# A change to a kernel

A Trainium2 kernel in raw Bass. Each change is traced through the code before it is run; then its result is given, and at the end why.

## The inputs

From the reference program:

~~~python
D_MODEL = 2048
BATCH = 1
SEQ = 256
DEPTH = 1
CHUNK = 64
QBLOCK = 128
EPS = 1e-6
MLA_HEADS = 8
MLA_NOPE = 128
MLA_ROPE = 64
MLA_V = 128
MLA_QK = MLA_NOPE + MLA_ROPE
Q_LORA = 512
KV_LORA = 256
ROPE_THETA = 10000.0
DSA_HEADS = 8
DSA_HD = 128
IDX_HEADS = 16
IDX_HD = 64
DSA_TOPK = 256
REL_BUCKETS = 32
REL_MAX_DIST = 128
PEER_HEADS = 8
PEER_NKEYS = 128
PEER_EXPERTS = PEER_NKEYS * PEER_NKEYS
PEER_DKEY = 256
PEER_TOPK = 16
MIX_WIDTH = MLA_HEADS * MLA_V + DSA_HEADS * DSA_HD
IN_SPLITS = (Q_LORA, KV_LORA, MLA_ROPE,
             DSA_HEADS * DSA_HD, DSA_HEADS * DSA_HD, DSA_HEADS * DSA_HD,
             IDX_HEADS * IDX_HD, IDX_HD, IDX_HEADS)
IN_WIDTH = sum(IN_SPLITS)
IN_OFFSETS = tuple(int(o) for o in np.cumsum(IN_SPLITS)[:-1])
kernel_name = "hybrid_mla_dsa_peer_block"
_drawn_inputs = setup_inputs
def setup_inputs(seed: int = 0) -> dict:
    key = jax.random.key(seed)
    ks = jax.random.split(key, 20)
    f32 = jnp.float32
    def nrm(k, shape, scale):
        return jax.random.normal(k, shape, f32) * scale
    def gain(k, shape):
        return 1.0 + 0.01 * jax.random.normal(k, shape, f32)
    return {
        "x": nrm(ks[0], (BATCH, SEQ, D_MODEL), 1.0),
        "g_attn": gain(ks[1], (DEPTH, D_MODEL)),
        "w_in": nrm(ks[2], (DEPTH, D_MODEL, IN_WIDTH), D_MODEL ** -0.5),
        "g_cq": gain(ks[3], (DEPTH, Q_LORA)),
        "g_ckv": gain(ks[4], (DEPTH, KV_LORA)),
        "w_uq": nrm(ks[5], (DEPTH, Q_LORA, MLA_HEADS * MLA_QK), Q_LORA ** -0.5),
        "w_ukv": nrm(ks[6], (DEPTH, KV_LORA, MLA_HEADS * (MLA_NOPE + MLA_V)), KV_LORA ** -0.5),
        "g_mla_q": gain(ks[7], (DEPTH, MLA_QK)),
        "g_mla_k": gain(ks[8], (DEPTH, MLA_QK)),
        "g_dsa_q": gain(ks[9], (DEPTH, DSA_HD)),
        "g_dsa_k": gain(ks[10], (DEPTH, DSA_HD)),
        "rel_bias": nrm(ks[11], (REL_BUCKETS, DSA_HEADS), 0.5),
        "w_o": nrm(ks[12], (DEPTH, MIX_WIDTH, D_MODEL), MIX_WIDTH ** -0.5),
        "g_ffn": gain(ks[13], (DEPTH, D_MODEL)),
        "w_pq": nrm(ks[14], (DEPTH, D_MODEL, PEER_HEADS * PEER_DKEY), D_MODEL ** -0.5),
        "sub_keys": nrm(ks[15], (DEPTH, PEER_HEADS, 2, PEER_NKEYS, PEER_DKEY // 2), (PEER_DKEY // 2) ** -0.5),
        "u_tab": nrm(ks[16], (DEPTH, PEER_EXPERTS, D_MODEL), D_MODEL ** -0.5),
        "v_tab": nrm(ks[17], (DEPTH, PEER_EXPERTS, D_MODEL), PEER_HEADS ** -0.5),
    }
def setup_inputs(seed=0):
    import zlib
    import numpy as np
    out = dict(_drawn_inputs(seed))
    spreads = {}
    factors = {'g_cq': 8.0,
     'g_ckv': 7.848,
     'g_mla_q': 8.0,
     'g_mla_k': 8.0,
     'g_dsa_q': 41.918,
     'g_dsa_k': 42.111,
     'g_ffn': 24.16,
     'rel_bias': 6.302}
    for name, (base, spread) in spreads.items():
        noise = np.random.default_rng([zlib.crc32(name.encode()), seed]).standard_normal(out[name].shape)
        drawn = base * np.exp(spread * noise) if base else spread * noise
        out[name] = __import__('jax').numpy.asarray(drawn.astype(out[name].dtype))
    for name, factor in factors.items():
        out[name] = (out[name] * factor).astype(out[name].dtype)
    return out
~~~

## The kernel

This version passes the check below. Parts that the changes do not touch are left out, as marked.

~~~python
import math
from contextlib import ExitStack
import concourse.bass as bass
import numpy as np
from concourse import mybir
def build_block(nc, io):
    F32 = mybir.dt.float32
    F32R = mybir.dt.float32r
    U32 = mybir.dt.uint32
    ALU = mybir.AluOpType
    ACT = mybir.ActivationFunctionType
    AX = mybir.AxisListType.X
    ds = bass.ds
    P = 128
    SEQ, D = io["x"].shape
    TT = SEQ // P
    KD = D // P
    IN_W = io["w_in"].shape[1]
    QL, CKV, ROPE = 512, 256, 64
    NH, NOPE, HD = 8, 128, 128
# ... lines 21 to 23 left out
    TOPK, NKEY = 16, 128
# ... lines 25 to 34 left out
    UNIT = 1024
    SKEW = 16
    PIECE = UNIT // 2
    NRAW, NPART = 4, 4
    N_IN = -(-IN_W // 512)
    LAST_W = IN_W - 512 * (N_IN - 1)
    U_IN, U_WO, U_PQ = 8 * N_IN, 8 * (D // 512), 2 * 16
    NX = 4
    XW = D // NX
    B_IN = 0
    B_WO = B_IN + U_IN
    B_PQ = B_WO + U_WO
    B_U = B_PQ + U_PQ
    SHARE = 4
    N_SP = P - P // SHARE
    N_DN = SEQ - N_SP
    NRING, NROW = 4, 5
    N_PICK = NH * TOPK
    N_OWN = N_PICK * N_SP // P
    N_TURN = N_PICK - N_OWN
# ... lines 55 to 57 left out
    with ExitStack() as ctx:
        def sb(name, shape, dt=F32):
            return ctx.enter_context(nc.sbuf_tensor(name, shape, dt))
        def sem(name):
            return ctx.enter_context(nc.semaphore(name))
        with ExitStack() as split_ctx:
            def split_sb(name, shape):
                return split_ctx.enter_context(nc.sbuf_tensor(name, shape, F32R))
            hT_hi = split_sb("hT_hi", [P, KD, SEQ])
            hT_lo = split_sb("hT_lo", [P, KD, SEQ])
            whi = [split_sb(f"w_hi{i}", [P, PIECE]) for i in range(NPART)]
            wlo = [split_sb(f"w_lo{i}", [P, PIECE]) for i in range(NPART)]
        late = sb("late", [P, 2 * KD * SEQ + 2 * NPART * PIECE])
        acts = sb("acts", [P, NKEY * SEQ])
        raw_all = sb("raw", [P, NRAW * UNIT])
        raw = [raw_all[:, UNIT * i:UNIT * i + UNIT] for i in range(NRAW)]
        ident = sb("ident", [P, P])
# ... lines 75 to 79 left out
        early = sb("early", [P, 1536])
        stat = sb("stat", [P, 288])
        junk = sb("junk", [P, 192], mybir.dt.bfloat16)
        ps = ctx.enter_context(nc.psum_tensor("ps", [P, 8, 512], F32))
# ... lines 84 to 94 left out
        def region(at, n):
            return acts[:, at:at + n]
# ... lines 97 to 127 left out
        x2 = [region(A_X2 + D * b, D) for b in range(TT)]
        x2n = [region(D * b, D) for b in range(TT)]
        A_QR = TT * D
        qr = region(A_QR, 16 * SEQ).rearrange("p (c t) -> p c t", c=16)
        A_SUBK = A_X2 + TT * D
        subk = region(A_SUBK, 16 * NKEY).rearrange("p (c n) -> p c n", c=16)
        A_HF = NKEY * N_DN
        A_HS = A_HF + KD * N_DN
        A_ACC = A_HS + 2 * D
        A_ROW = A_ACC + D
        assert A_ROW + D <= NKEY * SEQ
        hF = region(A_HF, KD * N_DN).rearrange("p (k t) -> p k t", k=KD)
        hs = [region(A_HS + D * i, D) for i in range(2)]
        acc = region(A_ACC, D)
        acc_copy = region(A_HF, D)
        lent = hs[1]
        lenders, helpers = [slice(i, P, SHARE) for i in range(SHARE - 1)], slice(SHARE - 1, P, SHARE)
        row = [region(A_ROW, D)] + [late[:, (2 + i) * D:(3 + i) * D] for i in range(4)]
        ring = [raw_all[:, 2 * UNIT * i:2 * UNIT * i + 2 * UNIT] for i in range(2)] + [late[:, 2 * UNIT * i:2 * UNIT * i + 2 * UNIT] for i in range(2)]
        idx = sel[:, 0:N_PICK].bitcast(U32)
        w_sp = sel[:, N_PICK:2 * N_PICK]
# ... lines 149 to 166 stand in the diff
        o_rest = [acts[0:P, 26 * N_DN:26 * N_DN + D], acts[0:N_DN - P, 26 * N_DN + D:26 * N_DN + 2 * D]]
        outT = region(52 * N_DN, KD * N_DN).rearrange("p (k t) -> p k t", k=KD)
        assert 2 * D <= 26 * N_DN
        ss_x, rs_x = stat[:, 0:2], stat[:, 2:4]
        ss_c, rs_c = stat[:, 4:8], stat[:, 8:12]
# ... lines 172 to 179 left out
        raw_ready = [sem(f"raw_ready{i}") for i in range(NRAW)]
        hi_done, lo_done, piece_used = sem("hi_done"), sem("lo_done"), sem("piece_used")
# ... lines 182 to 185 left out
        x_back, subk_in, x2_done, x2_stored, x2_back = sem("x_back"), sem("subk_in"), sem("x2_done"), sem("x2_stored"), sem("x2_back")
# ... lines 187 to 194 left out
        qr_done, score_mm, score_done = sem("qr_done"), sem("score_mm"), sem("score_done")
        head_step, slot_ready, cexp_done, slot_done = sem("head_step"), sem("slot_ready"), sem("cexp_done"), sem("slot_done")
        slotT_mm, slotT_done, ones_set, applied = sem("slotT_mm"), sem("slotT_done"), sem("ones_set"), sem("applied")
# ... lines 198 to 200 left out
        unit_used, row_used = sem("unit_used"), sem("row_used")
        hF_done, gain_row_in, hs_ready, idx_ready = sem("hF_done"), sem("gain_row_in"), sem("hs_ready"), sem("idx_ready")
        hs_in, idx_in, gsp_in, mask_set, acc_set, turn_kept = sem("hs_in"), sem("idx_in"), sem("gsp_in"), sem("mask_set"), sem("acc_set"), sem("turn_kept")
        lent_in, acc_sum = sem("lent_in"), sem("acc_sum")
        gsp_ready, a_done, w_ready, acc_in = sem("gsp_ready"), sem("a_done"), sem("w_ready"), sem("acc_in")
# ... lines 206 to 233 left out
        for b, slot_no in ((0, 26), (1, 28)):
# ... lines 235 to 246 left out
        SELECT_AT = 38
# ... lines 248 to 260 left out
        def side_bank(x):
            return 4 + x % 4
        NT = 6
        def norm_bank(k):
# ... lines 265 to 270 stand in the diff
            return FIRST_G + 2 * g
        def pair_bank(p):
            return (p + 4) % 8
        block = ctx.enter_context(nc.Block())
        def width(n):
            return LAST_W if isinstance(n, int) and n == N_IN - 1 else 512
        @block.sync
        def _(sp):
            def load(u, j, src):
                if not (isinstance(u, int) and u < NRAW):
                    sp.wait_ge(lo_done, u * 2 - 2 * (NRAW - 1))
                dst = raw[j % NRAW][:, 0:src.free_size()]
                if len(src.shape) == 3:
                    dst = dst.rearrange("p (k n) -> p k n", k=src.shape[1])
                sp.dma_start(dst, src).then_inc(raw_ready[j % NRAW], 16)
            win = io["w_in"].rearrange("(k p) n -> p k n", p=P)
            for n in range(8):
                k = slice(2 * n, 2 * n + 2)
# ... lines 289 to 292 left out
            sp.dma_start(ident[:, :], io["ident"]).then_inc(const_in, 16)
# ... lines 294 to 340 left out
            for n in range(4):
                sp.wait_ge(out_ready, 4 * n + 4)
                cols = slice(n * 512, n * 512 + 512)
# ... lines 344 to 349 left out
        def _(pool):
            pool.dma_start(acts[0:32, A_BIAS:A_BIAS + 512], io["bucket_hot"]).then_inc(hot_in, 16)
            pool.dma_start(acts[0:32, A_BIAS + 512:A_BIAS + 520], io["rel_bias"]).then_inc(hot_in, 16)
            pool.dma_start(iota[:, :], io["iota"]).then_inc(mask_in, 16)
            pool.dma_start(early[:, 1280:1408], io["rope_tab"]).then_inc(mask_in, 16)
            pool.dma_start(early[:, 512:1024], io["chunk_mask"]).then_inc(mask_in, 16)
            pool.dma_start(early[:, 1408:1536], io["rope_gain"].to_broadcast([P, 128])).then_inc(mask_in, 16)
            x_cols, x_rows = acts[:, 0:TT * D].rearrange("p (b d) -> p b d", b=TT), io["x"].rearrange("(b p) d -> p b d", p=P)
            for n in range(NX):
                pool.wait_ge(piece_used, 2 * n + 2)
                cols = slice(n * XW, n * XW + XW)
                pool.dma_start(x_cols[:, :, cols], x_rows[:, :, cols]).then_inc(x_in[n], 16)
            for i in range(6):
                pool.wait_ge(piece_used, 10 + 4 * i)
# ... lines 364 to 366 left out
            pool.wait_ge(piece_used, 48)
            pool.dma_start(io["bias_scratch"], acts[0:8, A_VEC:A_VEC + 512].unsqueeze(1).to_broadcast([8, SKEW, 512])).then_inc(vec_out, 16)
            pool.wait_ge(vec_out, 16)
            for b in range(TT):
                for p in range(0, P, SKEW):
                    first = SEQ - 1 - b * P - p
                    src = bass.AP(io["bias_scratch"].tensor, first, [[511, SKEW], [512 * SKEW, NH], [1, SEQ]])
                    pool.dma_start(bias[b][p:p + SKEW], src).then_inc(bias_in, 16)
            pool.wait_ge(logit_mm, 8)
            pool.dma_start(acts[:, A_X2:A_X2 + TT * D].rearrange("p (b d) -> p b d", b=TT), io["x"].rearrange("(b p) d -> p b d", p=P)).then_inc(x_back, 16)
            pool.wait_ge(ylo_done, 8)
            pool.dma_start(subk, io["sub_keys"]).then_inc(subk_in, 16)
            pool.dma_start(row[0], io["g_row"].to_broadcast([P, D])).then_inc(gain_row_in, 16)
            pool.wait_ge(x2_done, 16)
# ... lines 381 to 425 stand in the diff
        def _(act):
            links = [0]
            def link(*ins):
                for i in ins:
# ... lines 430 to 432 left out
            def split_hi(u, j, w=PIECE):
                act.wait_ge(raw_ready[j % NRAW], (u - j % NRAW) * (16 // NRAW) + 16)
                for half in range(2):
                    if not (isinstance(u, int) and 2 * u + half < NPART):
                        act.wait_ge(piece_used, u * 2 + (half + 1 - NPART))
                    nc.scalar.activation(whi[(2 * j + half) % NPART][:, 0:w], raw[j % NRAW][:, half * w:half * w + w], ACT.Copy).then_inc(hi_done, 1)
            def norm_square(nth, xs, junk_to, b, n):
# ... lines 440 to 443 left out
                cols = slice(n * XW, n * XW + XW)
                nc.scalar.activation(junk_to[b][:, cols], xs[b][:, cols], ACT.Square, accum_out=ss_part[:, b, n:n + 1]).then_inc(x_sq, 1)
            def norm_root(nth):
                act.wait_ge(x_sum, nth + 1)
                nc.scalar.activation(rs_x, ss_x, ACT.Sqrt, bias=eps[:, :], scale=1.0 / D).then_inc(x_root, 1)
# ... lines 449 to 472 left out
            def exps(j):
                S = P * (JOBS[j][2] + 1)
# ... lines 475 to 480 left out
            def probT_out(j):
                S = P * (JOBS[j][2] + 1)
# ... lines 483 to 507 left out
            for s in range(SLOTS):
# ... lines 509 to 548 left out
                for c in range(2 * (s - 1 - DOTS_AT), 2 * (s - 1 - DOTS_AT) + 2):
                    if 0 <= c < DOTS:
                        S = P * (c // (IH // 2) + 1)
# ... lines 552 to 561 left out
                for j, at in enumerate(JOB_AT):
                    if s == at + 2:
                        exps(j)
                for j, at in enumerate(JOB_AT):
                    if s == at + 3:
                        probT_out(j)
                for j, at in enumerate(JOB_AT):
                    if s == at + 4:
                        y_out(j)
            for i in range(4):
                for j in range(4):
                    split_hi(B_WO + 16 + 4 * i + j, j)
                if i:
                    for b in range(TT):
                        norm_square(1, x2, x2n, b, i - 1)
            split_hi(B_PQ, 0)
            nc.scalar.activation(table_warm, eps[:, :], ACT.Sqrt)
            split_hi(B_PQ + 1, 1)
            for b in range(TT):
                norm_square(1, x2, x2n, b, NX - 1)
# ... lines 582 to 607 stand in the diff
                dst = acts_c[c]
                if c >= FIRST_G:
                    dst = gelu_buf[c % 2]
                    if c >= FIRST_G + 2:
                        act.wait_ge(applied, c - FIRST_G - 1)
                nc.scalar.activation(dst, ps[:, c % 4, 0:N_DN], ACT.Gelu).then_inc(gelu_done, 1)
            def hot_scale(g):
                act.wait_ge(hot_eq, g + 1)
                for k in range(4):
                    nc.scalar.activation(hot0[:, k, :], hot0[:, k, :], ACT.Copy, scale=slotT[:, 2, 4 * g + k:4 * g + k + 1]).then_inc(hot_done, 1)
            scale_after = {group_chunk(g) - 1: g for g in range(N_GRP)}
            def odd_unit(c):
                act.wait_ge(unit_used, c + 1 - NRING)
                src = io["u_tab"] if c < NKEY else io["v_tab"]
                act.dma_start(ring[c % NRING], src[c % NKEY * P:c % NKEY * P + P, :]).then_inc(unit_in[c % NRING], 16)
            for c in range(NKEY):
                gelu(c)
                if c % 2:
                    odd_unit(c + NRING)
                if c == FIRST_G - 1:
                    act.wait_ge(slot_ready, TT * NH)
# ... lines 629 to 639 stand in the diff
                                     ACT.Copy).then_inc(outT_done, 1)
        @block.vector
        def _(dve):
            links = [0]
            V = nc.vector
            def link(*ins):
                for i in ins:
                    i.then_inc(dve_chain, 1)
                links[0] += len(ins)
# ... lines 649 to 658 stand in the diff
            def norm_reciprocal(nth):
                dve.wait_ge(x_root, nth + 1)
                V.reciprocal(rs_x, rs_x).then_inc(rs_ready, 1)
            def norm_lo(nth, gain, k):
                dve.wait_ge(hThi_done, nth * KD + k + 1)
                V.scalar_tensor_tensor(hT_lo[:, k, :], norm_chunk(nth, k), gains[:, gain + k:gain + k + 1],
                                       hT_hi[:, k, :].bitcast(F32), ALU.mult, ALU.subtract).then_inc(hTlo_done, 1)
# ... lines 666 to 668 left out
            for u in range(16):
                split_lo(u, u)
                for k in range(2 * u + 2, min(2 * u + 4, KD)):
                    norm_lo(0, G_ATTN, k)
                if u == 9:
                    dve.wait_ge(vec_mm, 1)
                    V.tensor_copy(acts[0:8, A_VEC:A_VEC + 512], ps[0:8, 7, :]).then_inc(vec_ready, 1)
# ... lines 676 to 682 left out
            half = ROPE // 2
# ... lines 684 to 706 left out
            def score_keys(c):
                b, pr = c // (IH // 2), c % (IH // 2)
                S = P * (b + 1)
                acc = work[b][:, 0:S]
# ... lines 711 to 729 left out
            def logits(j):
                g, pr, b = JOBS[j]
                S = P * (b + 1)
# ... lines 733 to 736 left out
                for hh in range(2):
                    h = 2 * pr + hh
                    add = bias[b][:, h, 0:S] if g else chunk_mask[:, b, 0:S]
# ... lines 740 to 743 left out
            def normalise(j):
                S = P * (JOBS[j][2] + 1)
# ... lines 746 to 757 left out
            def residual(i):
# ... lines 759 to 764 left out
                for b in range(TT):
                    cols = x2[b][:, n * 512:n * 512 + 512]
                    V.tensor_tensor(cols, ps[:, 2 * (i % 2) + b, :], cols, ALU.add).then_inc(x2_done, 1)
            for s in range(SLOTS):
# ... lines 769 to 812 left out
                turn = s - SELECT_AT
# ... lines 814 to 819 left out
                if 0 <= turn - 4 * TT < TT:
                    b = turn - 4 * TT
                    S = P * (b + 1)
# ... lines 823 to 830 left out
                if s in (ROOT2_AT, ROOT2_AT + 1):
                    b = s - ROOT2_AT
                    kd = proj[b][:, O_KD:O_VD].rearrange("p (h d) -> p h d", h=NH)
                    V.tensor_tensor(kd, kd, per_head(b, 3, HD), ALU.mult).then_inc(tok_ready, 1)
# ... lines 835 to 845 left out
            for i in range(4):
                for j in range(4):
                    split_lo(B_WO + 16 + 4 * i + j, j)
                    if j == 1:
                        residual(3 + i)
            split_lo(B_PQ, 0)
            residual(7)
            split_lo(B_PQ + 1, 1)
# ... lines 854 to 856 left out
            for b in range(TT):
                V.tensor_scalar(diag[b], ident[:, :], rs_x[:, b:b + 1], None, ALU.mult).then_inc(diag_done, 1)
# ... lines 859 to 861 left out
            for j in range(2, 4):
                split_lo(B_PQ + j, j)
                for k in range(8 * (j - 2), 8 * (j - 2) + 8, 4):
                    n0 = P // SHARE
# ... lines 866 to 909 stand in the diff
                for n in range(rows_done[0], rows_done[0] + count):
                    dve.wait_ge(row_in[n % NROW], 16 * (n // NROW + 1))
                    if n < N_OWN:
                        turn = n // N_TURN
                        if n % N_TURN == 0:
                            dve.wait_ge(hs_in, 32 if turn < 2 else 48)
                        V.scalar_tensor_tensor(row[n % NROW], row[n % NROW], 1.0, hs[turn % 2], ALU.mult, ALU.mult,
                                               accum_out=a_sel[:, n:n + 1]).then_inc(row_used, 1)
                    else:
# ... lines 919 to 933 stand in the diff
                    dve.wait_ge(gate_mm, g)
                for f, dst in ((1, hot1), (0, hot0)):
                    ins = V.tensor_tensor(dst, iota[:, :].unsqueeze(1).to_broadcast([P, 4, P]),
                                          slotT[:, f, 4 * g:4 * g + 4].unsqueeze(2).to_broadcast([P, 4, P]), ALU.is_equal)
                ins.then_inc(hot_eq, 1)
# ... lines 939 to 945 stand in the diff
                    dve.wait_ge(applied, applies_made[0])
                a = acts_e[:, :, 4 * g:4 * g + 4].rearrange("p e t -> p t e")
                V.tensor_tensor(a, a, ps[:, 4 + g % 2, :].rearrange("p (t e) -> p t e", t=4), ALU.mult).then_inc(gated, 1)
                gates_made[0] += 1
            def apply(c):
                dve.wait_ge(gelu_done, c + 1)
                if c == FIRST_G:
                    dve.wait_ge(ones_set, 1)
                if gates_made[0]:
                    dve.wait_ge(gated, gates_made[0])
                V.tensor_tensor(acts_c[c], acts_c[c], gelu_buf[c % 2], ALU.mult).then_inc(applied, 1)
                applies_made[0] += 1
            dve.wait_ge(cexp_done, 1)
            gates = slot[:, 2, :].rearrange("p (h j) -> p h j", j=TOPK)
            link(V.tensor_reduce(gate_sum[:, 0, :], gates, AX, ALU.add))
            link(V.reciprocal(gate_sum[:, 1, :], gate_sum[:, 0, :]))
            V.tensor_tensor(gates, gates, gate_sum[:, 1, :].unsqueeze(2).to_broadcast([P, TT * NH, TOPK]), ALU.mult).then_inc(slot_done, 1)
            dve.wait_ge(slot_done, 1)
            V.tensor_copy(w_sp, slot[:, 2, 0:N_PICK]).then_inc(gsp_ready, 1)
# ... lines 965 to 967 left out
            dve.wait_ge(slotT_mm, TT)
            n0 = P // SHARE
            V.tensor_copy(slotT[:, :, 0:n0], ps[:, 6, 0:384].rearrange("p (f t) -> p f t", f=3)[:, :, helpers]).then_inc(slotT_done, 1)
            V.tensor_copy(slotT[:, :, n0:N_DN], ps[:, 7, 0:384].rearrange("p (f t) -> p f t", f=3)).then_inc(slotT_done, 1)
# ... lines 972 to 974 left out
            next_row()
# ... lines 976 to 978 left out
            next_row()
            gate(1)
            g = 2
            for c in range(FIRST_G + 4, NKEY):
                if c % 2 == 0:
                    hots(g)
                else:
                    gate(g)
                    g += 1
# ... lines 988 to 1008 stand in the diff
                    V.tensor_copy(acc_copy, acc).then_inc(turn_kept, 1)
                    dve.wait_ge(turn_kept, turn + 1)
                    V.tensor_scalar(acc, acc, own_row, None, ALU.mult).then_inc(acc_set, 1)
                    dve.wait_ge(acc_set, turn + 2)
            dve.wait_ge(lent_in, 48)
            V.tensor_tensor(acc, acc, lent, ALU.add).then_inc(acc_sum, 1)
            dve.wait_ge(x2_back, 32)
            for p in range(KD // 2):
                dve.wait_ge(outT_mm, p + 1)
                cols = slice(256 * p, 256 * p + 256)
                for part in range(2):
                    rows = x_rest[part].shape[0]
                    V.tensor_tensor(o_rest[part][:, cols], ps[0:rows, pair_bank(p), 256 * part:256 * part + 256], x_rest[part][:, cols], ALU.add).then_inc(out_ready, 1)
        @block.tensor
        def _(pe):
            mm = nc.tensor.matmul
# ... lines 1025 to 1030 left out
            def tall_unit(u, j, k0, par, w, start, stop):
                for kk in range(2):
                    k, part = k0 + kk, (2 * j + kk) % NPART
                    pe.wait_ge(lo_done, u * 2 + (kk + 1))
# ... lines 1035 to 1056 left out
            def indexer_dots(c):
                b, pr = c // (IH // 2), c % (IH // 2)
                S = P * (b + 1)
# ... lines 1060 to 1065 left out
            def products(j):
                g, pr, b = JOBS[j]
                S = P * (b + 1)
# ... lines 1069 to 1113 left out
            for s in range(SLOTS):
# ... lines 1115 to 1158 left out
                for j, at in enumerate(JOB_AT):
                    if s == at + 3:
                        values(j)
            pe.wait_ge(ylo_done, 8)
            with pe.Fori(0, 2) as i:
                for par in range(2):
                    pe.wait_ge(x2_done, i * 4 + (2 * par + 6))
                    for j in range(4):
                        tall_unit(i * 8 + (B_WO + 16 + 4 * par + j), j, NH + 2 * j, par, 512, j == 0, j == 3)
# ... lines 1168 to 1170 left out
            def wide_piece(i, base, j, c):
                pe.wait_ge(lo_done, i * 8 + (2 * base + j + 1))
                for kk in range(4):
                    k = 4 * (j % 4) + kk
                    w = slice(kk * P, kk * P + P)
                    out = ps[:, c, 0:SEQ]
                    mm(out, whi[j % NPART][:, w], hT_hi[:, k, :], start=k == 0, stop=False)
# ... lines 1178 to 1214 stand in the diff
                ins.then_inc(unit_used, 1)
            def slot_transposes():
                pe.wait_ge(slot_done, 1)
                for b in range(TT):
                    for f in range(3):
                        ins = nc.tensor.transpose(ps[:, 6 + b, f * P:f * P + P], slot[:, f, b * P:b * P + P], ident[:, :])
                    ins.then_inc(slotT_mm, 1)
            def gate_group(g, par, first):
                if not first:
                    pe.wait_ge(gated, g - 1)
                pe.wait_ge(hot_done, g * 4 + 4)
                for k in range(4):
                    ins = mm(ps[:, 4 + par, k * P:k * P + P], hot1[:, k, :], hot0[:, k, :], start=True, stop=True)
# ... lines 1228 to 1231 left out
            with pe.Fori(1, FG) as i:
# ... lines 1233 to 1246 left out
            def out_transposes(p):
                pe.wait_ge(outT_done, p + 1)
                for part, t0, rows in ((0, N_DN - P, P), (1, 0, N_DN - P)):
                    for k in range(2):
                        at = 256 * part + P * k
                        ins = nc.tensor.transpose(ps[0:rows, pair_bank(p), at:at + P], outT[:, 2 * p + k, t0:t0 + rows], ident[:, :])
                ins.then_inc(outT_mm, 1)
            def v_chunk(i, q, first=False, last=False):
                pe.wait_ge(unit_in[q], i * 16 + (16 * NKEY // NRING + 16))
                for k in range(KD):
                    if first and k == 8:
                        pe.wait_ge(gelu_done, NKEY)
                    at = N_DN * (k % 2)
# ... lines 1260 to 1284 left out
def shape_constants(seq):
    half, chunk, tiles = 32, 64, seq // 128
    pos = np.arange(seq)
    freqs = np.float32(10000.0) ** (np.float32(-2.0) * np.arange(half, dtype=np.float32) / np.float32(2 * half))
    ang = pos.astype(np.float32)[:, None] * freqs[None, :]
    rope = np.stack([np.cos(ang), np.sin(ang)]).reshape(2, tiles, 128, half).transpose(2, 0, 1, 3).reshape(128, -1)
    mask = np.where(pos[None, :] // chunk <= pos[:, None] // chunk, 0.0, -1.0e30)
    mask = mask.reshape(tiles, 128, seq).transpose(1, 0, 2).reshape(128, -1)
    distance = np.arange(512) - (seq - 1)
    hot = np.arange(32)[:, None] == t5_bucket_of_distance(distance)[None, :]
    made = {
        "ident": np.eye(128), "iota": np.tile(np.arange(128), (128, 1)), "eps": np.full((128, 1), 1e-6),
# ... lines 1297 to 1299 left out
def kernel(**inputs):
    import concourse.bacc as _bacc
    from concourse import mybir as _mybir
    from concourse.bass_utils import run_bass_kernel_spmd as _run
# ... lines 1304 to 1309 stand in the diff
        "gains": np.concatenate([columns(a["g_attn"]), columns(a["g_ffn"]), columns(a["g_cq"]), columns(a["g_ckv"]),
# ... lines 1311 to 1319 stand in the diff
    f32 = _mybir.dt.float32
    io = {n[3:]: nc.dram_tensor(n, v.shape, _mybir.dt.from_np(v.dtype), kind="ExternalInput").ap() for n, v in arrays.items()}
    io["out"] = nc.dram_tensor("out_0", (seq, d), f32, kind="ExternalOutput").ap()
    io["x2_scratch"] = nc.dram_tensor("x2_scratch", (seq, d), f32, kind="Internal").ap()
    io["bias_scratch"] = nc.dram_tensor("bias_scratch", (8, 16, 512), f32, kind="Internal").ap()
    build_block(nc, io)
    r = _run(nc, [arrays], core_ids=[0])
    return r.results[0]["out_0"].reshape(1, seq, d)
~~~

## The check

Each version is built for the chip and then run in the instruction-level simulator with its race detector on. The run must end, and the outputs must be finite and agree with the reference within bounds. A version can fail by a data race, a semaphore race, a deadlock, NaN or inf, wrong values, a read of memory that it has not written, or a refusal by the build. The simulator fills memory that was never written with NaN and refuses most reads of bytes that still belong to an earlier tile.

## Change 1, to the kernel above

~~~diff
--- before.py
+++ after.py
@@ -149,18 +149,19 @@
         a_sel = sel[:, 2 * N_PICK:2 * N_PICK + N_OWN]
         own_row, help_count = sel[:, 2 * N_PICK + N_OWN:2 * N_PICK + N_OWN + 1], sel[:, 2 * N_PICK + N_OWN + 1:2 * N_PICK + N_OWN + 2]
         A_SCORE = NKEY * N_DN - TT * 2048
-        A_TK = A_SCORE - 2560
+        A_TK = A_ROW + D
+        assert A_TK + 1504 <= NKEY * SEQ
         A_ONES = FIRST_G * N_DN
         score = [region(A_SCORE + 2048 * b, 2048).rearrange("p (c n) -> p c n", c=16) for b in range(TT)]
         A_SLOT = A_TK
         slot = region(A_SLOT, 3 * SEQ).rearrange("p (f s) -> p f s", f=3)
         h_score = region(A_TK + 768, 256).rearrange("p (f n) -> p f n", f=2)
         cand = region(A_TK + 1024, 256)
-        pick = region(A_TK + 1280, 512).rearrange("p (f k j) -> p f k j", f=2, k=TOPK)
-        pair16 = lambda at: region(A_TK + 1792 + at, 32).rearrange("p (f j) -> p f j", f=2)
+        pick = early[:, 512:1024].rearrange("p (f k j) -> p f k j", f=2, k=TOPK)
+        pair16 = lambda at: region(A_TK + 1280 + at, 32).rearrange("p (f j) -> p f j", f=2)
         top_v, top_iu, top_i, c_digit_u, c_digit = pair16(0), pair16(32).bitcast(U32), pair16(64), pair16(96).bitcast(U32), pair16(128)
-        c_v, c_iu = region(A_TK + 1952, 16), region(A_TK + 1968, 16).bitcast(U32)
-        gate_sum = region(A_TK + 1984, 32).rearrange("p (f j) -> p f j", f=2)
+        c_v, c_iu = region(A_TK + 1440, 16), region(A_TK + 1456, 16).bitcast(U32)
+        gate_sum = region(A_TK + 1472, 32).rearrange("p (f j) -> p f j", f=2)
         acts_c = [region(N_DN * c, N_DN) for c in range(NKEY)]
         acts_e = region(0, NKEY * N_DN).rearrange("p (e t) -> p e t", t=N_DN)
         x_rest = [acts[0:P, 0:D], acts[0:N_DN - P, D:2 * D]]
@@ -265,6 +266,8 @@
             return 2 + k % NT
         def norm_chunk(nth, k):
             return ps[:, norm_bank(k), 0:SEQ] if nth else xT[:, k, :]
+        HEAD_ORDER = [(h + 6) % NH for h in range(NH)]
+        N_AHEAD = 3
         def group_chunk(g):
             if g < 2:
                 return FIRST_G + 2 + g
@@ -381,45 +384,48 @@
             pool.dma_start(io["x2_scratch"].rearrange("(b p) d -> p b d", p=P), acts[:, A_X2:A_X2 + TT * D].rearrange("p (b d) -> p b d", b=TT)).then_inc(x2_stored, 16)
             pool.wait_ge(x2_stored, 16)
             def gather(n):
+                if n == 0:
+                    pool.wait_ge(hs_ready, 2)
                 table = io["u_rows"] if n < N_OWN else io["v_tab"]
                 k = n % N_OWN
                 if n >= NROW:
                     pool.wait_ge(row_used, n + 1 - NROW)
                 pool.indirect_dma_start(row[n % NROW], None, table, bass.IndirectOffsetOnAxis(ap=idx[:, k:k + 1], axis=0)).then_inc(row_in[n % NROW], 16)
+            def lend_picks(h):
+                pool.wait_ge(idx_ready, N_AHEAD + h)
+                at = N_OWN + TOPK * (h % 2)
+                pool.dma_start(idx[helpers, TOPK * h:TOPK * h + TOPK], idx[lenders[h // 2], at:at + TOPK]).then_inc(idx_in, 16)
+                pool.wait_ge(idx_in, 16 * (h + 1))
+            def gathers(first, end):
+                for n in range(first, end):
+                    if n < N_OWN and n % TOPK == 0:
+                        lend_picks(n // TOPK)
+                    gather(n)
             pool.dma_start(acc, io["x2_scratch"][0:P, :]).then_inc(acc_in, 16)
+            gathers(0, 1)
             pool.wait_ge(hs_ready, 2)
             for i in range(2):
                 pool.dma_start(hs[i][helpers, :], hs[i][lenders[i], :]).then_inc(hs_in, 16)
-            pool.wait_ge(score_done, 8)
-            pool.memset(region(A_ONES, A_TK - A_ONES), 1.0).then_inc(ones_set, 1)
+            gathers(1, NROW)
+            pool.wait_ge(score_done, 2 * NH)
+            pool.memset(region(A_ONES, A_SCORE - A_ONES), 1.0).then_inc(ones_set, 1)
+            gathers(NROW, NROW + 8)
             pool.wait_ge(slot_ready, NH)
             pool.memset(region(A_SCORE, 2048), 1.0).then_inc(ones_set, 1)
-            pool.wait_ge(idx_ready, 1)
-            for i, rows in enumerate(lenders):
-                pool.dma_start(idx[helpers, N_TURN * i:N_TURN * i + N_TURN], idx[rows, N_OWN:N_PICK]).then_inc(idx_in, 16)
-            pool.wait_ge(idx_in, 48)
-            for n in range(NROW + 8):
-                gather(n)
+            gathers(NROW + 8, NROW + 24)
             pool.wait_ge(slot_ready, 2 * NH)
             pool.memset(region(A_SCORE + 2048, 2048), 1.0).then_inc(ones_set, 1)
-            for n in range(NROW + 8, NROW + 16):
-                gather(n)
+            gathers(NROW + 24, NROW + 31)
             pool.wait_ge(gsp_ready, 1)
             for i, rows in enumerate(lenders):
                 pool.dma_start(w_sp[helpers, N_TURN * i:N_TURN * i + N_TURN], w_sp[rows, N_OWN:N_PICK]).then_inc(gsp_in, 16)
-            pool.wait_ge(slotT_mm, TT)
-            pool.memset(region(A_TK, 2560), 1.0).then_inc(ones_set, 1)
-            for n in range(NROW + 16, N_TURN + NROW - 1):
-                gather(n)
             pool.wait_ge(row_used, N_TURN)
             pool.dma_start(hs[0][helpers, :], hs[0][lenders[2], :]).then_inc(hs_in, 16)
-            for n in range(N_TURN + NROW - 1, N_OWN + N_TURN + NROW - 1):
-                gather(n)
+            gathers(N_TURN + NROW - 1, N_OWN + N_TURN + NROW - 1)
             for i in range(2):
                 pool.wait_ge(turn_kept, i + 1)
                 pool.dma_start(lent[lenders[i], :], acc_copy[helpers, :]).then_inc(lent_in, 16)
-                for n in range(N_OWN + (i + 1) * N_TURN + NROW - 1, min(N_OWN + (i + 2) * N_TURN + NROW - 1, 2 * N_OWN)):
-                    gather(n)
+                gathers(N_OWN + (i + 1) * N_TURN + NROW - 1, min(N_OWN + (i + 2) * N_TURN + NROW - 1, 2 * N_OWN))
             pool.wait_ge(row_used, 2 * N_OWN)
             pool.dma_start(lent[lenders[2], :], acc[helpers, :]).then_inc(lent_in, 16)
         @block.scalar
@@ -582,26 +588,23 @@
             norm_root(1)
             for k in range(KD):
                 norm_hi(1, G_FFN, k)
-            def chunk_pair(i, base, out):
-                for j in range(4):
-                    split_hi(i * 4 + (base + j), j)
-                    if j == 1 and not (isinstance(i, int) and i == 0):
-                        out(i * 2 - 1, 1)
-                    if j == 3:
-                        out(i * 2, 0)
-            def queries_out(c, par):
-                act.wait_ge(piece_used, c * 4 + (2 * B_PQ + 4))
-                nc.scalar.activation(acts[:, ds(c * SEQ + A_QR, SEQ)], ps[:, par, 0:SEQ], ACT.Copy).then_inc(qr_done, 1)
-            for j in range(2, 4):
-                split_hi(B_PQ + j, j)
-            queries_out(0, 0)
-            with act.Fori(1, U_PQ // 4) as i:
-                chunk_pair(i, B_PQ, queries_out)
-            queries_out(15, 1)
-            for g in range(8):
-                q, b = g // TT, g % TT
-                act.wait_ge(score_mm, g + 1)
-                nc.scalar.activation(score[b][:, 4 * q:4 * q + 4, :], ps[:, 2 + g % 4, :].rearrange("p (c n) -> p c n", c=4), ACT.Copy).then_inc(score_done, 1)
+            def queries_out(c):
+                act.wait_ge(piece_used, 2 * B_PQ + 4 * c + 4)
+                nc.scalar.activation(qr[:, c, :], ps[:, c % 2, 0:SEQ], ACT.Copy).then_inc(qr_done, 1)
+            def scores_out(hp):
+                for b in range(TT):
+                    g = TT * hp + b
+                    act.wait_ge(score_mm, g + 1)
+                    nc.scalar.activation(score[b][:, 2 * hp:2 * hp + 2, :], ps[:, 2 + g % 4, 0:2 * P].rearrange("p (c n) -> p c n", c=2),
+                                         ACT.Copy).then_inc(score_done, 1)
+            for u in range(2, U_PQ):
+                split_hi(B_PQ + u, u)
+                if u % 2 and u >= 3:
+                    queries_out((u - 3) // 2)
+                if u >= 7 and u % 4 == 3:
+                    scores_out((u - 7) // 4)
+            queries_out(15)
+            scores_out(NH - 1)
             act.wait_ge(x2_stored, 16)
             def gelu(c):
                 act.wait_ge(unit_used, c + 1)
@@ -629,11 +632,11 @@
                     nc.scalar.activation(slot[:, 2, :], slot[:, 2, :], ACT.Exp).then_inc(cexp_done, 1)
                 if c in scale_after:
                     hot_scale(scale_after[c])
+                if c == NKEY - 8:
+                    act.wait_ge(row_used, N_OWN)
+                    nc.scalar.activation(a_sel, a_sel, ACT.Gelu).then_inc(a_done, 1)
             for c in range(NKEY + 1, 2 * NKEY - NRING, 2):
                 odd_unit(c + NRING)
-                if c == NKEY + 3:
-                    act.wait_ge(row_used, N_OWN)
-                    nc.scalar.activation(a_sel, a_sel, ACT.Gelu).then_inc(a_done, 1)
             for p in range(KD // 2):
                 act.wait_ge(pair_mm, p + 1)
                 nc.scalar.activation(outT[:, 2 * p:2 * p + 2, :], ps[:, pair_bank(p), 0:2 * N_DN].rearrange("p (k t) -> p k t", k=2),
@@ -649,10 +652,12 @@
                 dve.wait_ge(dve_chain, links[0])
             def split_lo(u, j, w=PIECE):
                 for half in range(2):
-                    dve.wait_ge(hi_done, u * 2 + (half + 1))
-                    slot_no = (2 * j + half) % NPART
-                    V.tensor_tensor(wlo[slot_no][:, 0:w], raw[j % NRAW][:, half * w:half * w + w], whi[slot_no][:, 0:w].bitcast(F32),
-                                    ALU.subtract).then_inc(lo_done, 1)
+                    split_lo_half(u, j, half, w)
+            def split_lo_half(u, j, half, w=PIECE):
+                dve.wait_ge(hi_done, u * 2 + (half + 1))
+                slot_no = (2 * j + half) % NPART
+                V.tensor_tensor(wlo[slot_no][:, 0:w], raw[j % NRAW][:, half * w:half * w + w], whi[slot_no][:, 0:w].bitcast(F32),
+                                ALU.subtract).then_inc(lo_done, 1)
             def norm_sum(nth):
                 dve.wait_ge(x_sq, 2 * NX * (nth + 1))
                 V.tensor_reduce(ss_x, ss_part, AX, ALU.add).then_inc(x_sum, 1)
@@ -866,44 +871,53 @@
                     V.tensor_tensor(hF[:, k:k + 4, 0:n0], hT_hi[:, k:k + 4, helpers].bitcast(F32), hT_lo[:, k:k + 4, helpers].bitcast(F32), ALU.add)
                     V.tensor_tensor(hF[:, k:k + 4, n0:N_DN], hT_hi[:, k:k + 4, P:SEQ].bitcast(F32), hT_lo[:, k:k + 4, P:SEQ].bitcast(F32),
                                     ALU.add).then_inc(hF_done, 1)
-            with dve.Fori(1, U_PQ // 4) as i:
-                for j in range(4):
-                    split_lo(i * 4 + (B_PQ + j), j)
-            dve.wait_ge(gain_row_in, 16)
-            for i in range(2):
-                V.scalar_tensor_tensor(hs[i], x2[0], rs_x[:, 0:1], row[0], ALU.mult, ALU.mult).then_inc(hs_ready, 1)
-            V.tensor_reduce(help_count, ident[:, helpers], AX, ALU.add).then_inc(mask_set, 1)
-            dve.wait_ge(mask_set, 1)
-            V.tensor_scalar(own_row, help_count, -1.0, 1.0, ALU.mult, ALU.add).then_inc(mask_set, 1)
+            for u in range(4, 8):
+                split_lo(B_PQ + u, u)
             steps = [0]
             def step(*ins):
                 ins[-1].then_inc(head_step, 1)
                 steps[0] += 1
                 dve.wait_ge(head_step, steps[0])
-            def top_k(i):
+            def top_k(b, hp, between=lambda: None):
+                i, to = NH * b + hp, TOPK * (NH * b + HEAD_ORDER[hp])
+                dve.wait_ge(score_done, TT * hp + b + 1)
                 halves = [h_score[:, f, :] for f in range(2)]
                 step(V.tensor_copy(h_score, region(A_SCORE + 256 * i, 256).rearrange("p (f n) -> p f n", f=2)))
+                between()
                 step(*[V.max(top_v[:, f, 0:8], halves[f]) for f in range(2)])
+                between()
                 step(*[V.max_index(top_iu[:, f, 0:8], top_v[:, f, 0:8], halves[f]) for f in range(2)],
                      *[V.match_replace(halves[f], top_v[:, f, 0:8], halves[f], REMOVED) for f in range(2)])
+                between()
                 step(*[V.max(top_v[:, f, 8:16], halves[f]) for f in range(2)])
+                between()
                 step(*[V.max_index(top_iu[:, f, 8:16], top_v[:, f, 8:16], halves[f]) for f in range(2)])
+                between()
                 step(V.tensor_copy(top_i, top_iu),
                      V.tensor_tensor(cand.rearrange("p (i j) -> p i j", i=TOPK), top_v[:, 0, :].unsqueeze(2).to_broadcast([P, TOPK, TOPK]),
                                      top_v[:, 1, :].unsqueeze(1).to_broadcast([P, TOPK, TOPK]), ALU.add))
+                between()
                 step(V.max(c_v[:, 0:8], cand))
+                between()
                 step(V.max_index(c_iu[:, 0:8], c_v[:, 0:8], cand), V.match_replace(cand, c_v[:, 0:8], cand, REMOVED))
+                between()
                 step(V.max(c_v[:, 8:16], cand))
+                between()
                 step(V.max_index(c_iu[:, 8:16], c_v[:, 8:16], cand))
+                between()
                 step(V.tensor_scalar(c_digit_u[:, 0, :], c_iu, 4, None, ALU.logical_shift_right),
                      V.tensor_scalar(c_digit_u[:, 1, :], c_iu, 15, None, ALU.bitwise_and))
+                between()
                 step(V.tensor_copy(c_digit, c_digit_u))
+                between()
                 step(V.tensor_tensor(pick, c_digit.unsqueeze(3).to_broadcast([P, 2, TOPK, TOPK]),
                                      iota[:, 0:TOPK].unsqueeze(1).unsqueeze(1).to_broadcast([P, 2, TOPK, TOPK]), ALU.is_equal))
+                between()
                 step(V.tensor_tensor(pick, pick, top_i.unsqueeze(2).to_broadcast([P, 2, TOPK, TOPK]), ALU.mult))
+                between()
                 for f in range(2):
-                    V.tensor_reduce(slot[:, f, TOPK * i:TOPK * i + TOPK], pick[:, f], AX, ALU.add)
-                V.tensor_scalar(slot[:, 2, TOPK * i:TOPK * i + TOPK], c_v, c_v[:, 0:1], None, ALU.subtract).then_inc(slot_ready, 1)
+                    V.tensor_reduce(slot[:, f, to:to + TOPK], pick[:, f], AX, ALU.add)
+                V.tensor_scalar(slot[:, 2, to:to + TOPK], c_v, c_v[:, 0:1], None, ALU.subtract).then_inc(slot_ready, 1)
                 dve.wait_ge(slot_ready, i + 1)
             rows_done = [0]
             def next_row(count=1):
@@ -919,15 +933,36 @@
                         dve.wait_ge(row_used, n)
                         V.scalar_tensor_tensor(acc, row[n % NROW], w_sp[:, n - N_OWN:n - N_OWN + 1], acc, ALU.mult, ALU.add).then_inc(row_used, 1)
                     rows_done[0] += 1
-            dve.wait_ge(score_done, 8)
-            dve.wait_ge(x2_stored, 16)
-            for i in range(NH):
-                top_k(i)
-            V.scalar_tensor_tensor(idx, slot[:, 0, 0:N_PICK], float(NKEY), slot[:, 1, 0:N_PICK], ALU.mult, ALU.add).then_inc(idx_ready, 1)
+            lo_halves = [2 * 8]
+            def weights_low():
+                if lo_halves[0] < 2 * U_PQ:
+                    split_lo_half(B_PQ + lo_halves[0] // 2, lo_halves[0] // 2, lo_halves[0] % 2)
+                    lo_halves[0] += 1
+            def row_numbers(hp):
+                h = HEAD_ORDER[hp]
+                cols = slice(TOPK * h, TOPK * h + TOPK)
+                V.scalar_tensor_tensor(idx[:, cols], slot[:, 0, cols], float(NKEY), slot[:, 1, cols], ALU.mult, ALU.add).then_inc(idx_ready, 1)
+            for hp in range(N_AHEAD):
+                top_k(0, hp, weights_low)
+                row_numbers(hp)
+                weights_low()
+                weights_low()
+            while lo_halves[0] < 2 * U_PQ:
+                weights_low()
+            dve.wait_ge(gain_row_in, 16)
+            for i in range(2):
+                V.scalar_tensor_tensor(hs[i], x2[0], rs_x[:, 0:1], row[0], ALU.mult, ALU.mult).then_inc(hs_ready, 1)
+            V.tensor_reduce(help_count, ident[:, helpers], AX, ALU.add).then_inc(mask_set, 1)
+            dve.wait_ge(mask_set, 1)
+            V.tensor_scalar(own_row, help_count, -1.0, 1.0, ALU.mult, ALU.add).then_inc(mask_set, 1)
             dve.wait_ge(hs_ready, 2)
-            for i in range(NH, TT * NH):
-                top_k(i)
-                next_row(1 + i % 2)
+            for hp in range(N_AHEAD, NH):
+                top_k(0, hp)
+                row_numbers(hp)
+                next_row(2)
+            for hp in range(NH):
+                top_k(1, hp)
+                next_row(2)
             next_row(6)
             def hots(g):
                 if g:
@@ -939,7 +974,7 @@
             gates_made, applies_made = [0], [0]
             def gate(g):
                 if g == 0:
-                    dve.wait_ge(ones_set, 4)
+                    dve.wait_ge(ones_set, 3)
                     dve.wait_ge(gelu_done, FIRST_G)
                 dve.wait_ge(gate_mm, g + 1)
                 if applies_made[0]:
@@ -988,21 +1023,24 @@
                 apply(c - 1)
                 if rows_done[0] < N_OWN:
                     next_row()
+                if c == NKEY - 6:
+                    assert rows_done[0] == N_OWN
+                    dve.wait_ge(a_done, 1)
+                    dve.wait_ge(gsp_in, 48)
+                    V.tensor_tensor(w_sp[:, 0:N_OWN], a_sel, w_sp[:, 0:N_OWN], ALU.mult).then_inc(w_ready, 1)
+                    dve.wait_ge(acc_in, 16)
+                    dve.wait_ge(mask_set, 2)
+                    V.tensor_scalar(acc, acc, own_row, None, ALU.mult).then_inc(acc_set, 1)
+                    dve.wait_ge(w_ready, 1)
+                    dve.wait_ge(acc_set, 1)
+                if c > NKEY - 6:
+                    next_row()
             assert g == N_GRP
             apply(NKEY - 1)
-            next_row(N_OWN - rows_done[0])
-            dve.wait_ge(a_done, 1)
-            dve.wait_ge(gsp_in, 48)
-            V.tensor_tensor(w_sp[:, 0:N_OWN], a_sel, w_sp[:, 0:N_OWN], ALU.mult).then_inc(w_ready, 1)
-            dve.wait_ge(acc_in, 16)
-            dve.wait_ge(mask_set, 2)
-            V.tensor_scalar(acc, acc, own_row, None, ALU.mult).then_inc(acc_set, 1)
-            dve.wait_ge(w_ready, 1)
-            dve.wait_ge(acc_set, 1)
-            dve.wait_ge(unit_used, NKEY)
             for turn in range(3):
-                next_row(N_TURN)
+                next_row(N_OWN + (turn + 1) * N_TURN - rows_done[0])
                 if turn < 2:
+                    dve.wait_ge(unit_used, NKEY)
                     dve.wait_ge(row_used, N_OWN + (turn + 1) * N_TURN)
                     if turn:
                         dve.wait_ge(lent_in, 16 * turn)
@@ -1178,37 +1216,39 @@
                     mm(out, whi[j % NPART][:, w], hT_lo[:, k, :], start=False, stop=False)
                     ins = mm(out, wlo[j % NPART][:, w], hT_hi[:, k, :], start=False, stop=k == KD - 1)
                 ins.then_inc(piece_used, 1)
-            def wide_pair(i, base, out_done, before=lambda piece: None):
-                for c in range(2):
-                    if not (isinstance(i, int) and i == 0):
-                        pe.wait_ge(out_done, i * 2 + (c - 1))
-                    for j in range(4):
-                        before(4 * c + j)
-                        wide_piece(i, base, 4 * c + j, c)
             def rest_of_norm(piece):
                 for k in range(NT + 4 * piece, min(NT + 4 * piece + 4, KD)):
                     norm_transpose(k)
                 if piece < 4:
                     pe.wait_ge(hTlo_done, KD + 4 * piece + 4)
-            wide_pair(0, B_PQ, qr_done, rest_of_norm)
-            with pe.Fori(1, U_PQ // 4) as i:
-                wide_pair(i, B_PQ, qr_done)
-            pe.wait_ge(subk_in, 16)
-            for g in range(8):
-                q, b = g // TT, g % TT
-                pe.wait_ge(qr_done, 4 * q + 4)
-                if g >= 4:
-                    pe.wait_ge(score_done, g - 3)
-                for i in range(4):
-                    c = 4 * q + i
-                    ins = mm(ps[:, 2 + g % 4, i * P:i * P + P], qr[:, c, b * P:b * P + P], subk[:, c, :], start=True, stop=True)
-                ins.then_inc(score_mm, 1)
+            def head_scores(hp):
+                pe.wait_ge(qr_done, 2 * hp + 2)
+                for b in range(TT):
+                    g = TT * hp + b
+                    if g >= 4:
+                        pe.wait_ge(score_done, g - 3)
+                    for i in range(2):
+                        c = 2 * hp + i
+                        ins = mm(ps[:, 2 + g % 4, i * P:i * P + P], qr[:, c, b * P:b * P + P], subk[:, c, :], start=True, stop=True)
+                    ins.then_inc(score_mm, 1)
+            for c in range(16):
+                if c >= 2:
+                    pe.wait_ge(qr_done, c - 1)
+                for j in range(4):
+                    if c < 2:
+                        rest_of_norm(4 * c + j)
+                    wide_piece(c // 2, B_PQ, 4 * (c % 2) + j, c % 2)
+                if c == 2:
+                    pe.wait_ge(subk_in, 16)
+                if c >= 2 and c % 2 == 0:
+                    head_scores(c // 2 - 1)
+            head_scores(NH - 1)
             pe.wait_ge(hF_done, 4)
             def u_chunk(i, q):
                 if not (isinstance(i, int) and i == 0):
                     pe.wait_ge(gelu_done, i * 4 + (q - 3))
                 elif q == 2:
-                    pe.wait_ge(score_done, 8)
+                    pe.wait_ge(score_done, 2 * NH)
                 pe.wait_ge(unit_in[q], i * 16 + 16)
                 for k in range(KD):
                     ins = mm(ps[:, q, 0:N_DN], ring[q][:, k * P:k * P + P], hF[:, k, :], start=k == 0, stop=k == KD - 1)
@@ -1304,6 +1344,7 @@
     a = {n: np.asarray(v) for n, v in inputs.items()}
     seq, d = a["x"].shape[1:]
     columns = lambda g: g.reshape(-1, 128).T
+    by_head = [(c + 12) % 16 for c in range(16)]
     sent = {
         "x": a["x"][0], "w_in": a["w_in"][0], "w_uq": a["w_uq"][0], "w_ukv": a["w_ukv"][0], "w_o": a["w_o"][0],
         "rel_bias": a["rel_bias"], "v_tab": a["v_tab"][0], "u_rows": a["u_tab"][0], "g_row": a["g_ffn"],
@@ -1311,9 +1352,9 @@
                                  columns(a["g_mla_q"][:, 0:128]), columns(a["g_mla_k"][:, 0:128]), columns(a["g_dsa_q"]), columns(a["g_dsa_k"])], axis=1),
         "rope_gain": np.concatenate([a["g_mla_q"][:, 128:], a["g_mla_k"][:, 128:]], axis=1),
         "xT": a["x"][0].reshape(seq, -1, 128).transpose(2, 1, 0),
-        "w_pq": a["w_pq"][0].reshape(2, 8, 128, 16, 128).transpose(3, 0, 2, 1, 4).reshape(-1, 1024),
+        "w_pq": a["w_pq"][0].reshape(2, 8, 128, 16, 128).transpose(3, 0, 2, 1, 4)[by_head].reshape(-1, 1024),
         "u_tab": a["u_tab"][0].reshape(128, 128, 16, 128).transpose(0, 3, 2, 1).reshape(-1, 2048),
-        "sub_keys": a["sub_keys"][0].reshape(16, 128, 128).transpose(2, 0, 1),
+        "sub_keys": a["sub_keys"][0].reshape(16, 128, 128)[by_head].transpose(2, 0, 1),
     }
     arrays = {f"in_{n}": np.ascontiguousarray(v) for n, v in {**sent, **shape_constants(seq)}.items()}
     nc = _bacc.Bacc("TRN2", target_bir_lowering=False, num_devices=1)
~~~

### Trace

1. The hunks, in the diff's order:
   - `A_TK` moves to `A_ROW + D`, `pick` to `early[:, 512:1024]`, and the small top-k offsets shrink.
   - `HEAD_ORDER` and `N_AHEAD = 3` are new.
   - Pool: `gather`, `lend_picks`, `gathers`; `idx_ready`, `idx_in`, `hs_ready`, `score_done`, `ones_set` order; one memset is gone.
   - ACT: the Fori becomes a flat loop with `queries_out` and `scores_out`; the `a_sel` Gelu moves to `c == NKEY - 8`.
   - DVE: `split_lo_half`, interleaved `top_k`, `row_numbers`, later `hs`, `ones_set` 3, earlier `w_ready`/`acc_set`.
   - PE: flat chunk loop with `head_scores` on banks 2 to 5.
   - Host: `by_head` permutes `w_pq` and `sub_keys`.

2. Sizes. N_SP = 96, N_DN = 160, N_OWN = 96, N_TURN = 32. A_HF = 20480, A_HS = 23040, A_ACC = 27136, A_ROW = 29184, A_TK = 31232. The end is 31232 + 1504 = 32736, at most 32768. Offsets inside: slot 0 to 768, h_score to 1024, cand to 1280, pair16 1280 to 1440, c_v to 1456, c_iu to 1472, gate_sum to 1504. Nothing overlaps within. Whether an unprinted name lives at 31232 upwards or shares `early[:, 512:1024]` with a live tile cannot be settled, since those lines are left out.

3. Is the head permutation consistent? `by_head[0]` = 12, head 6 half 0; `by_head[4]` = 0, head 0; `by_head[15]` = 11, head 5. `HEAD_ORDER` = 6, 7, 0, 1, 2, 3, 4, 5. `top_k` reads `A_SCORE + 256 * i` with i = 8b + hp, which is where `score[b][:, 2 * hp:2 * hp + 2, :]` lies, and writes at 16·(8b + h). Weights and keys use the same order, so the values agree.

4. Weight pieces. B_PQ = 80 + 32 = 112. For c = 0, j = 0 PE waits `lo_done` 225; for c = 7, j = 2, i = 3 gives 24 + 224 + 7 = 255; for c = 15, j = 3 it is 56 + 224 + 8 = 288. Units 112 to 143 make halves up to 288. The slot is j % 4 on both sides. DVE makes halves 0 to 15 plainly and the other 48 through `weights_low`, the `while` finishing them. Three `top_k` calls need `score_done` 1, 3, 5. Score 5 needs head 2, query chunk 5 and units up to 11, plus the ACT splits up to unit 15 that precede `scores_out(2)`. Can DVE starve that? `top_k(0, 0)` needs `score_done` 1, reached at u = 7 on ACT, whose split needs 12 pieces, all with low halves made. Each `top_k` then gives 14 low halves plus two, so after hp = 0 there are 32 halves, units 0 to 15. `scores_out(1)` at u = 11 and `scores_out(2)` at u = 15 are covered. No cycle.

5. PSUM. `queries_out(c)` reads bank c % 2, and PE waits `qr_done` c - 1 before rewriting it. `head_scores(0)` writes bank 2 while norm chunks used banks 2 to 7: the last holder of banks 2 to 5 is k = 12 to 15, and `pe.wait_ge(hTlo_done, KD + 4 * piece + 4)` reaches 32 at piece 3. For g >= 4 the wait `score_done` g - 3 frees the bank; g = 15 waits 12. The banks are guarded.

6. Lending. Head h has hp = h + 2, so its `idx_ready` count is h + 3, exactly `N_AHEAD + h`. Owner columns 96 to 127 come from hp 0 and 1. For h = 5 the wait is 8, source row group lenders[2], columns 112 to 127. `idx_in` is waited on in full after each DMA, 16 to 96. No later DVE write touches a lent column.

7. Ones. The first memset covers A_ONES to 16384 after `score_done` 16 and `hs_ready` 2, so PE has finished `subk` and DVE has finished `x2[0]`. The score halves are filled after `slot_ready` 8 and 16. Three increments meet `gate`'s 3. The old fourth memset guarded the former A_TK bytes, now inside the first.

8. Where do the early gathers land? `row[0]` is in acts at 29184, and n = 0 waits `hs_ready` 2, after the last gain-row read. `row[1]` to `row[4]` are `late[:, (2 + i) * D:(3 + i) * D]`: columns 4096 to 12288. `late` has 2·16·256 + 2·4·512 = 12288 columns, the size of the split tensors allocated in `split_ctx` and released just before `late` is taken. In order they are hT_hi 0 to 4096, hT_lo 4096 to 8192, w_hi 8192 to 10240, w_lo 10240 to 12288. So `row[1]` and `row[2]` are hT_lo, `row[3]` is w_hi, `row[4]` is w_lo.

9. What holds n = 1 to 4 until PE has finished with those bytes? Before the change every gather followed `pool.wait_ge(score_done, 8)`, which implies `qr_done` 16 and all pieces. Now the text is `pool.wait_ge(hs_ready, 2)`, two DMAs, `gathers(1, NROW)`, and only then `pool.wait_ge(score_done, 2 * NH)`. For n = 1 to 4, `row_used` is not waited on, and `lend_picks` runs only at n = 0, where `idx_ready` 3 implies `score_done` 5.

10. Does `hs_ready` 2 imply it through DVE? DVE makes it after low half 288. That half waits `hi_done` 288, and ACT's last split waits `piece_used` 143·2 + 2 - 4 = 284. PE owes four pieces up to 288, the whole of chunk 15, each with `mm(out, whi[...], hT_lo[:, k, :], ...)` and a `wlo` product. The waits DVE passes before `hs` are `gain_row_in` and these. Nothing reports the last pieces. Low half 288 only enables piece 288, so its own reads of wlo and hT_lo are necessarily unproven. The indirect DMAs write hT_lo, w_hi and w_lo beside those reads. The Trainium skill's overview says unsynchronised concurrent access to one memory is a real hazard between engines, and its DMA page gives a completion semaphore as the ordering an author has. Here no semaphore edge exists.

11. Remaining places. Pool's later gathers: gather(12) needs `row_used` 8, met during the first block; gather(28) needs 24, met by 26 rows; gather(35) needs 31, met by `next_row(6)`. `a_done` at ACT chunk 120 depends on row pace set partly in left-out constants. `acc_set` still starts at 1, so the turn waits 2 and 3 fit.

12. Forecast: the counts and head order hold, but gathers 1 to 4 overwrite hT_lo, w_hi and w_lo with no edge from PE's last pieces. The missing edge exists on every schedule, so a race report should come first; wrong values would be only its consequence.

Verdict before the run: it fails with a data race (chance of passing: 7 in 100).

### Result

The version failed with a data race.

~~~text
RaceCondition: Single-core race (core 0)
WRITE(late) without proper synchronization with prior op READ(hT_lo) which is PE instruction #2463, but this WRITE is only synchronized with PE instructions through #2457. The current op is SDMA packets on SWDGE queue 0 (qPoolDynamic) engines 0,1,2,3,4,5,6,7,8,9,10,11,12,13,14,15 (#42 on engine 0).
Prior Instruction I-9460 :  PE Matmult out=[dt.float32@ps_set+512:[[4096, 128], [1, 256]]] in=[dt.float32r@hT_lo_set:[[4096, 128], [1, 256]], dt.float32r@w_hi0_set:[[512, 128], [1, 128]]] start_tensor_calc=False stop_tensor_calc=False tile_size=(128, 128) tile_position=(0, 0) 
Current Instruction I-686 :  PL DMACopy out=[dt.float32@late_set+4096:[[12288, 128], [1, 2048]]] in=[dt.float32@in_u_rows_set:[[2048, 16384], [1, 2048]], dt.uint32@sel_set+1:[[354, 128], [1, 1]], R[Pool_last_index_684]] queue=qPoolDynamic mode=Copy oob_is_err=True cce_op=AluOpType.bypass single_packet=False ant_dge_precooked=False  update:S[row_in1]+=16
~~~

## Trying a fix

Step 10 found this: gather(1) writes `late` from column 4096, `row[1]`, while PE read #2463 of `hT_lo` for bank 1 is uncovered; Pool's PE order stops at #2457. Pool must wait for the last piece, 2 * (112 + 32) = 288, before `gathers(1, NROW)`; gather(0) can stay early.

~~~diff
--- before.py
+++ after.py
@@ -407,4 +407,5 @@
             for i in range(2):
                 pool.dma_start(hs[i][helpers, :], hs[i][lenders[i], :]).then_inc(hs_in, 16)
+            pool.wait_ge(piece_used, 2 * B_PQ + 2 * U_PQ)
             gathers(1, NROW)
             pool.wait_ge(score_done, 2 * NH)
~~~

PE raises `piece_used` to 288 on its last product, so gathers 1 to 4 follow every read of `hT_lo`, `w_hi` and `w_lo`; `hs_ready` already covers DVE. PE's pieces wait on nothing that Pool does after this point, so no cycle appears, and no count changes. The risk is a second fault behind the first: tiles in left-out lines over the new `A_TK` or `early[:, 512:1024]`, or a left-out ring load. Chance of passing: 83 in 100.

The patched version passed the check.

The pass bears out the missing order before gathers 1 to 4. The patched version was not run on a chip. It cures the fault: the wait for 288 falls on chunk 15's last piece, the last reader of `hT_lo`, `w_hi` and `w_lo`. It gives up the overlap of these gathers with the rest of the query product; gather 0 still goes early. The other hunks were tested only together.

## Why change 1 failed

A DMA may not overwrite bytes while nothing orders it after their last readers; the message and the code give this rule. Before the change `pool.wait_ge(score_done, 8)` stood ahead of every gather, and it comes after `qr_done` 16 and so after all pieces. A chip has no such order either and could feed gathered rows into the query product; not run.

The trace in hindsight. The forecast was right. Steps 8 to 10 decided it: the byte map of `late`, the missing wait before n = 1, and the `piece_used` value of 284 against 288.

Step 4 has two slips and step 10 has one. Step 4 says "the `while` finishing them": three calls at 14 + 2 give 48 low halves, and 16 + 48 = 64, so the `while` loop adds none. It also gives units up to 11 for score 5, but PE runs `head_scores(2)` after chunk 6, which needs 28 low halves, units up to 13. The starvation argument there still holds, since 32 low halves are made after hp = 0.

Step 10 lists the waits that DVE passes before `hs` and leaves out `score_done` 1, 3 and 5 in `top_k`. Count 5 proves PE only through chunk 6, so the gap between 284 and 288 stands.

Steps 2 and 11 left the unprinted neighbours of the moved buffers and the row pace open. The patched version passed, which settles both for the simulator. The same pass shows no failure from the head order, the lending or three `ones_set` increments.

To carry over. When a write is moved ahead of a wait, work out how far the remaining waits prove the readers of its bytes, under every name that those bytes have. Unless another wait proves more, a producer's last output proves only the readers that the waits for a free slot counted; with four slots here, the readers of the last four outputs are unproven.
